# A change to a kernel

A Trainium2 kernel in raw Bass. Each change is traced through the code before it is run; then its result is given, and at the end why.

## The inputs

From the reference program:

~~~python
D_MODEL = 1024
BATCH = 1
SEQ = 1024
DEPTH = 1
DEC_BATCH = 1
DEC_SEQ = 64
PAST_LEN = 128
CHUNK = 64
EPS = 1e-6
A_HEADS = 8
A_HEAD_DIM = 64
A_WIDTH = A_HEADS * A_HEAD_DIM
BAND_CHUNKS = 8
BAND_PAST = BAND_CHUNKS * CHUNK
BAND_LEN = BAND_PAST + CHUNK
REL_CLIP = 128
MASK_VALUE = -1e30
R_HEADS = 4
R_KEY_DIM = 128
R_VAL_DIM = 128
R_QK_WIDTH = R_HEADS * R_KEY_DIM
R_V_WIDTH = R_HEADS * R_VAL_DIM
ROPE_BASE = 10000.0
P_HEADS = 8
P_KEYS = 128
P_EXPERTS = P_KEYS * P_KEYS
P_QUERY_DIM = 256
P_HALF = P_QUERY_DIM // 2
P_TOPK = 16
P_TOKEN_BLOCK = 128
IN_SIZES = (A_WIDTH, A_WIDTH, A_WIDTH, R_QK_WIDTH, R_QK_WIDTH, R_V_WIDTH, R_V_WIDTH, D_MODEL, D_MODEL)
IN_WIDTH = sum(IN_SIZES)
kernel_name = "streaming_band_attn_retention_peer"
_drawn_inputs = setup_inputs
def setup_inputs(seed: int = 0) -> dict:
    key = jax.random.key(seed)
    ks = jax.random.split(key, 20)
    f32 = jnp.float32
    def nrm(k, shape, scale):
        return jax.random.normal(k, shape, f32) * scale
    rows = min(BAND_PAST, PAST_LEN)
    return {
        "x_prompt": nrm(ks[0], (BATCH, SEQ, D_MODEL), 1.0),
        "x_sample": nrm(ks[1], (DEC_BATCH, DEC_SEQ, D_MODEL), 1.0),
        "cache_attn_k": nrm(ks[2], (DEPTH, DEC_BATCH, rows, A_HEADS, A_HEAD_DIM), 1.0),
        "cache_attn_v": nrm(ks[3], (DEPTH, DEC_BATCH, rows, A_HEADS, A_HEAD_DIM), 1.0),
        "state_retention": nrm(ks[4], (DEPTH, DEC_BATCH, R_HEADS, R_KEY_DIM, R_VAL_DIM), 0.5),
        "mix_norm_g": 1.0 + nrm(ks[5], (DEPTH, D_MODEL), 0.02),
        "w_in": nrm(ks[6], (DEPTH, D_MODEL, IN_WIDTH), D_MODEL ** -0.5),
        "attn_q_norm_g": 1.0 + nrm(ks[7], (DEPTH, A_HEAD_DIM), 0.02),
        "attn_k_norm_g": 1.0 + nrm(ks[8], (DEPTH, A_HEAD_DIM), 0.02),
        "attn_rel_bias": nrm(ks[9], (DEPTH, A_HEADS, 2 * REL_CLIP + 1), 0.1),
        "ret_out_norm_g": 1.0 + nrm(ks[10], (DEPTH, R_HEADS, R_VAL_DIM), 0.02),
        "w_branch_attn": nrm(ks[11], (DEPTH, A_WIDTH, D_MODEL), A_WIDTH ** -0.5),
        "w_branch_ret": nrm(ks[12], (DEPTH, R_V_WIDTH, D_MODEL), R_V_WIDTH ** -0.5),
        "w_out": nrm(ks[13], (DEPTH, D_MODEL, D_MODEL), D_MODEL ** -0.5),
        "ffn_norm_g": 1.0 + nrm(ks[14], (DEPTH, D_MODEL), 0.02),
        "peer_w_query": nrm(ks[15], (DEPTH, D_MODEL, P_HEADS * P_QUERY_DIM), D_MODEL ** -0.5),
        "peer_sub_keys": nrm(ks[16], (DEPTH, P_HEADS, 2, P_KEYS, P_HALF), P_HALF ** -0.5),
        "peer_expert_u": nrm(ks[17], (DEPTH, P_EXPERTS, D_MODEL), D_MODEL ** -0.5),
        "peer_expert_v": nrm(ks[18], (DEPTH, P_EXPERTS, D_MODEL), P_HEADS ** -0.5),
    }
def setup_inputs(seed=0):
    import zlib
    import numpy as np
    out = dict(_drawn_inputs(seed))
    spreads = {}
    factors = {'attn_q_norm_g': 8.0,
     'attn_k_norm_g': 2.981,
     'attn_rel_bias': 3.928,
     'ret_out_norm_g': 3.522,
     'cache_attn_k': 8.0,
     'cache_attn_v': 8.0,
     'ffn_norm_g': 3.274}
    for name, (base, spread) in spreads.items():
        noise = np.random.default_rng([zlib.crc32(name.encode()), seed]).standard_normal(out[name].shape)
        drawn = base * np.exp(spread * noise) if base else spread * noise
        out[name] = jnp.asarray(drawn.astype(out[name].dtype))
    for name, factor in factors.items():
        out[name] = (out[name] * factor).astype(out[name].dtype)
    return out
~~~

## The kernel

This version passes the check below. Parts that the changes do not touch are left out, as marked.

~~~python
import math
from contextlib import ExitStack
import numpy as np
import concourse.bass as bass
from concourse import mybir
F32 = mybir.dt.float32
BF16 = mybir.dt.bfloat16
F32R = mybir.dt.float32r
U32 = mybir.dt.uint32
ALU = mybir.AluOpType
ACT = mybir.ActivationFunctionType
AX = mybir.AxisListType
# ... lines 13 to 27 left out
RH, RD = 4, 128
# ... lines 29 to 32 left out
PH, PK, TOPK = 8, 128, 16
# ... lines 34 to 41 left out
TD = TOK - S0
# ... lines 43 to 45 left out
def after(eng, sem, value):
    if not isinstance(value, int) or value > 0:
        eng.wait_ge(sem, value)
# ... lines 49 to 69 left out
def project(nc, d):
    NB = ZW // 512
    GR = 3
    GN = NT // GR
    with Stage(nc, "prj") as s:
# ... lines 75 to 77 left out
        half = s.sb("half", [P, GN])
# ... lines 79 to 120 left out
        def _(pool):
            nc.gpsimd.memset(half[:, :], -0.5).then_inc(half_set, 1)
            pool.wait_ge(half_set, 1)
            for g in range(GR):
                pool.wait_ge(mean_ready, g + 1)
                nc.gpsimd.tensor_tensor(rs[:, GN * g:GN * g + GN], ms[:, GN * g:GN * g + GN], half[:, :], ALU.pow).then_inc(rs_ready, 1)
# ... lines 127 to 181 left out
        def _(dve):
# ... lines 183 to 193 left out
            def low_h(g):
                for u in range(2 * GN):
                    i, c = GN * g + u // 2, u % 2
                    dve.wait_ge(hT_hi_ready, 2 * i + c + 1)
                    V.tensor_tensor(hT[1][:, 4 * c:4 * c + 4, i * P:(i + 1) * P], tp[:, u % 3, :].rearrange("p (k t) -> p k t", k=4),
                                    hT[0][:, 4 * c:4 * c + 4, i * P:(i + 1) * P].bitcast(F32), ALU.subtract).then_inc(hT_lo_ready, 1)
            def low_w(b, slot):
                for c in range(CH):
                    dve.wait_ge(w_hi_ready, CH * b + c + 1)
                    V.tensor_tensor(w_lo[:, slot, 2 * c:2 * c + 2, :], w_raw[:, c % 2, :, :],
                                    w_hi[:, slot, 2 * c:2 * c + 2, :].bitcast(F32), ALU.subtract).then_inc(w_lo_ready, 1)
# ... lines 205 to 255 left out
def mix(nc, d):
    with Stage(nc, "mix") as s:
# ... lines 258 to 292 left out
        half = s.sb("half", [P, 16])
# ... lines 294 to 297 left out
        S = s.pb("S", [P, 2, 1024])
# ... lines 299 to 435 left out
        def _(pool):
            nc.gpsimd.memset(half[:, :], -0.5).then_inc(halves_set, 1)
            pool.wait_ge(halves_set, 1)
            def prepare(m):
# ... lines 440 to 447 left out
                nc.gpsimd.tensor_tensor(qk_rs[:, :], qk_ms[:, :], half[:, :], ALU.pow).then_inc(qk_rs_ready, 1)
            def rotary(m):
# ... lines 450 to 457 left out
                for n, (a, ta, b, tb, op, out) in enumerate(((x1, cos, x2_, sin, ALU.subtract, rot[:, :, 0:RD // 2]),
# ... lines 459 to 465 left out
            def step(i, past):
# ... lines 467 to 482 left out
                if has(i):
                    pool.wait_ge(r_mean, i + 1)
                    nc.gpsimd.tensor_tensor(r_rs[:, :], r_ms[:, :], half[:, 0:RH], ALU.pow).then_inc(r_rs_ready, 1)
                if has(i - 1):
                    pool.wait_ge(f_mean, i)
                    nc.gpsimd.tensor_tensor(f_rs[:, :], f_ms[:, :], half[:, 0:1], ALU.pow).then_inc(f_rs_ready, 1)
# ... lines 489 to 495 left out
        def _(act):
# ... lines 497 to 512 left out
            def step(i, past):
# ... lines 514 to 531 left out
                def h2_halves(b):
                    if has(i - 2):
                        if b == 0 and has(i):
                            act.wait_ge(rotated, i + 1)
                        elif b == 0:
# ... lines 537 to 709 left out
        def _(pe):
# ... lines 711 to 734 left out
            def step(i, past):
# ... lines 736 to 787 left out
                def branch(n):
# ... lines 789 to 794 left out
                    elif n == 1 and has(i - 2):
                        pe.wait_ge(h2_out, 2 * (i - 2) + 1)
                    elif n == 1 and has(i):
                        pe.wait_ge(ret_out, i + 1)
                    elif n == 2:
# ... lines 800 to 802 left out
                        elif has(i):
                            pe.wait_ge(state_ready, RH * i + RH)
                    elif n == 3:
# ... lines 806 to 811 left out
                def turn_h2(b):
                    if has(i - 2):
# ... lines 814 to 817 left out
                        elif has(i):
                            pe.wait_ge(state_ready, RH * i + RH)
                        elif has(i - 1):
# ... lines 821 to 898 left out
def route(nc, d):
# ... lines 900 to 904 left out
    GW = GT * P
# ... lines 906 to 909 left out
    with Stage(nc, "rt") as s:
        wq = s.sb("wq", [P, KD, 2 * PH * PK])
        keys = s.sb("keys", [P, HC, PK])
        h2T = s.sb("h2T", [P, 2, KD, GW])
        qT = s.sb("qT", [P, 2, HC, GW])
        sc = s.sb("sc", [P, GT, HC, PK])
# ... lines 916 to 1007 left out
        def _(dve):
# ... lines 1009 to 1016 left out
            def tile(t, u, first=False):
# ... lines 1018 to 1069 left out
                V.tensor_tensor(shift[:, :, :], bv[:, :, :], bv[:, :, 0:1].broadcast_to([P, PH, TOPK]),
                                ALU.subtract).then_inc(shifted, 1)
# ... lines 1072 to 1098 left out
                V.tensor_tensor(ab[:, 1, :, :], place[:, 2, :, :], row[:, 2, :, :], ALU.subtract).then_inc(b_done, 1)
# ... lines 1100 to 1123 left out
                if isinstance(t, int) and t <= NS:
                    dve.wait_ge(out_ready, 2 * t + 1)
                    V.scalar_tensor_tensor(out=eid[:, :], in0=out[:, 0, :], scalar=float(PK), in1=out[:, 1, :],
# ... lines 1127 to 1144 left out
        def _(pe):
            pe.sem_inc(out_turned, 1)
            def queries(g, part):
                for hc in part:
# ... lines 1149 to 1153 left out
                    for k in range(KD):
                        n = len(GROUPS[g]) * P
                        last = nc.tensor.matmul(qp[:, hc % 3, 0:n], wq[:, k, hc * PK:(hc + 1) * PK], h2T[:, g % 2, k, 0:n],
                                                start=(k == 0), stop=(k == KD - 1))
                    last.then_inc(q_ready, 1)
            def scores(t):
                g, u, _ = beside(t)
                for hc in range(HC):
# ... lines 1162 to 1165 left out
                    last = nc.tensor.matmul(sp_[:, hc // 4, (hc % 4) * PK:(hc % 4 + 1) * PK], qT[:, g % 2, hc, u * P:(u + 1) * P],
# ... lines 1167 to 1186 left out
def spread(nc, d):
    B = 8
    BANKS = 4
    with Stage(nc, "spr") as s:
# ... lines 1191 to 1197 left out
        cols = s.sb("cols", [P, 2, B, P])
        g = s.sb("g", [P, 2, PK, P])
# ... lines 1200 to 1231 left out
        def _(dve):
# ... lines 1233 to 1238 left out
            def body(t, slot, pair, n):
                for q, step in steps(t, n):
# ... lines 1241 to 1247 left out
                    nc.vector.tensor_tensor(cols[:, q % 2, :, :], hot_j[:, q % 2, :, :].rearrange("p k b -> p b k"),
# ... lines 1249 to 1252 left out
        def _(pe):
            pe.sem_inc(spread_ready, FREE)
            def body(t, slot, pair, n):
                for q, step in steps(t, n):
# ... lines 1257 to 1259 left out
                    for b in range(B):
                        last = nc.tensor.matmul(gp[:, q % BANKS, b * P:(b + 1) * P], rows[:, q % 2, b, :], cols[:, q % 2, b, :],
# ... lines 1262 to 1284 left out
def experts(nc, d):
    NQ = PK // 2
    NG = 2
    GW = TD // NG
# ... lines 1289 to 1309 left out
    with Stage(nc, "exp") as s:
# ... lines 1311 to 1314 left out
        u = [s.sb("u_hi", [P, 2, KD * P], F32R), s.sb("u_lo", [P, 2, KD * P], F32R)]
        v = [s.sb("v_hi", [P, 4, D], F32R), s.sb("v_lo", [P, 4, D], F32R)]
        gt = s.sb("gt", [P, 2, TD])
        pr = s.sb("pr", [P, NG, GW])
        am = [s.sb("am_hi", [P, 2, 2, TD], F32R), s.sb("am_lo", [P, 2, 2, TD], F32R)]
        ring = s.sb("ring", [P, RING, D])
        own = s.sb("own", [P, 2, D])
        eid = s.sb("eid", [P, PICKS], U32)
        gate = s.sb("gate", [P, PICKS])
        dot = s.sb("dot", [P, PICKS])
        up = s.pb("up", [P, NG, 512])
        now = s.pb("now", [P, D])
        vp = s.pb("vp", [P, 4, 512])
        staged = acc[:, :, :].rearrange("p a b -> p (a b)").rearrange("p (k t) -> p k t", k=KD)
        names = """h2_in0 h2_in1 h2_in2 h2_in3 h2_hi_ready h2_lo_ready acc_in u_in0 u_in1 v_in0 v_in1 g_in0 g_in1
            u_hi_ready u_lo_ready v_hi_ready v_lo_ready up_ready gelu_ready prod_ready am_hi_ready am_lo_ready
            down_ready added y_stored eid_in gate_in own_in0 own_in1 taken dot_gelu weighed now_set now_out
            half_zeroed half_ready own_stored""".split()
        (h2_in0, h2_in1, h2_in2, h2_in3, h2_hi_ready, h2_lo_ready, acc_in, u_in0, u_in1, v_in0, v_in1, g_in0, g_in1,
         u_hi_ready, u_lo_ready, v_hi_ready, v_lo_ready, up_ready, gelu_ready, prod_ready, am_hi_ready, am_lo_ready,
         down_ready, added, y_stored, eid_in, gate_in, own_in0, own_in1, taken, dot_gelu, weighed, now_set, now_out,
         half_zeroed, half_ready, own_stored) = [s.sem(n) for n in names]
        u_in, v_in, g_in, own_in = (u_in0, u_in1), (v_in0, v_in1), (g_in0, g_in1), (own_in0, own_in1)
        h2_in = (h2_in0, h2_in1, h2_in2, h2_in3)
        row_in = [s.sem(f"row_in{r}") for r in range(RING)]
        block = s.block()
        def cols(g):
            return slice(g * GW, g * GW + GW)
        def own_loaded(p):
            return 16 * (p // 2 + 1) + (16 if p % 2 == 0 else 0)
        def load_picks(eng, out, src, sem):
            eng.dma_start(out[:, 0:N0].rearrange("p (t s) -> p t s", s=SLOTS),
                          src[0:NS, :, :].rearrange("t p s -> p t s")).then_inc(sem, 16)
            for c in range(2):
                eng.dma_start(out[HS * c:HS * c + HS, N0:PICKS], src[NS, 0:HS, HS * c:HS * c + HS]).then_inc(sem, 16)
        @block.sync
        def _(sp):
            load_picks(sp, eid, d["eid"], eid_in)
            for c in range(2):
                sp.dma_start(own[HS * c:HS * c + HS, 0, :], d["h2"][N0:N0 + HS, :]).then_inc(own_in[0], 16)
            def load(j, slot):
                after(sp, u_lo_ready, j - 1)
                sp.dma_start(u_raw[:, slot, :], d["u"][at(j, 1), :, :].rearrange("o p n -> p (o n)")).then_inc(u_in[slot], 16)
                after(sp, v_lo_ready, j - 1)
                sp.dma_start(v_raw[:, slot, :], d["v"].rearrange("(i j) e -> j i e", j=PK)[at(j, 1), :, :]
                             .rearrange("o i e -> i (o e)")).then_inc(v_in[slot], 16)
                after(sp, prod_ready, NG * j - 2)
                sp.dma_start(gt[:, slot, :], d["gates"][at(j, 1), :, :].rearrange("o i t -> i (o t)")).then_inc(g_in[slot], 16)
            load(0, 0)
            sp.dma_start(own[:, 1, :], d["h2"][0:P, :]).then_inc(own_in[1], 16)
            load(1, 1)
            load_picks(sp, gate, d["gate"], gate_in)
            sp.wait_ge(h2_lo_ready, KD)
            sp.dma_start(acc[:, :, :], d["x2"][S0:TOK, :].rearrange("(t p) e -> p t e", p=P)).then_inc(acc_in, 16)
            with sp.Fori(1, NQ) as q:
                load(2 * q, 0)
                load(2 * q + 1, 1)
            for t in range(NTD):
                sp.wait_ge(added, ND * (NQ - 1) + 2 * t + 2)
                if t < NTD - 1:
                    sp.dma_start(d["yp"][S0 + t * P:S0 + t * P + P, :], acc[:, t, :]).then_inc(y_stored, 16)
                else:
                    sp.dma_start(d["yp"][S0 + t * P:SEQ, :], acc[0:P - DEC, t, :]).then_inc(y_stored, 16)
                    sp.dma_start(d["ys"][:, :], acc[P - DEC:P, t, :]).then_inc(y_stored, 16)
            sp.wait_ge(y_stored, 16 * NTD + 16)
        @block.gpsimd
        def _(pool):
            def split_u(j):
                pool.wait_ge(u_hi_ready, j + 1)
                nc.gpsimd.tensor_tensor(u[1][:, j % 2, :], u_raw[:, j % 2, :], u[0][:, j % 2, :].bitcast(F32),
                                        ALU.subtract).then_inc(u_lo_ready, 1)
            def split_v(j):
                pool.wait_ge(v_hi_ready, j + 1)
                nc.gpsimd.tensor_tensor(v[1][:, j % 4, :], v_raw[:, j % 2, :], v[0][:, j % 4, :].bitcast(F32),
                                        ALU.subtract).then_inc(v_lo_ready, 1)
            def fetch(n):
                if n >= 2 * PICKS:
                    return
                after(pool, taken, n - RING + 1)
                c = column(n)
# ... lines 1395 to 1424 stand in the diff
            for k in range(0, KD, 2):
                act.dma_start(staged[:, k:k + 2, :], h2_v[:, k:k + 2, S0:TOK]).then_inc(h2_in[k // 2], 16)
            for k in range(KD):
                act.wait_ge(h2_in[k // 2], 16)
                nc.scalar.copy(h2[0][:, k, :], staged[:, k, :]).then_inc(h2_hi_ready, 1)
            def high_u(j, o, q):
                act.wait_ge(u_in[o], 16 * q + 16)
                after(act, up_ready, NG * j - 2)
                nc.scalar.copy(u[0][:, o, :], u_raw[:, o, :]).then_inc(u_hi_ready, 1)
            def high_v(j, slot, q):
                act.wait_ge(v_in[slot % 2], 16 * q + 16)
                after(act, down_ready, ND * (q - 1))
                nc.scalar.copy(v[0][:, slot, :], v_raw[:, slot % 2, :]).then_inc(v_hi_ready, 1)
            def gelu(j, g):
                act.wait_ge(up_ready, NG * j + g + 1)
                nc.scalar.activation(up[:, g, 0:GW], up[:, g, 0:GW], ACT.Gelu).then_inc(gelu_ready, 1)
            def high_am(j, g, half, o, q):
                act.wait_ge(prod_ready, NG * j + g + 1)
                after(act, down_ready, ND * (q - 1))
                nc.scalar.copy(am[0][:, half, o, cols(g)], pr[:, g, :]).then_inc(am_hi_ready, 1)
            def turn_over(q):
                p = phase_of(q)
                if q == FIRST[p] and p:
                    act.wait_ge(taken, START[p])
                    if p < NP_:
                        act.wait_ge(own_in[p % 2], own_loaded(p))
                        nc.scalar.copy(now[:, :], own[:, p % 2, :]).then_inc(now_set, 1)
                    elif p == NP_:
                        nc.scalar.activation(dot[:, :], dot[:, :], ACT.Gelu).then_inc(dot_gelu, 1)
                    elif p == NP_ + 1:
                        nc.scalar.copy(own[0:HS, 0, :], now[HS:P, :]).then_inc(now_out, 1)
                    else:
                        nc.scalar.copy(own[:, (p - 1) % 2, :], now[:, :]).then_inc(now_out, 1)
                if q == FIRST[p] + 1 and p == NP_ + 1:
                    act.wait_ge(half_ready, 1)
                    act.dma_start(d["yp"][N0:S0, :], own[0:HS, 0, :]).then_inc(own_stored, 16)
                elif q == FIRST[p] + 1 and p > NP_ + 1:
                    store(p - 1)
                elif q == FIRST[p] + 3 and 1 <= p < PHASES - 1:
                    r, t = p + 1, PARTS[(p + 1) % NP_][0]
                    if r <= NP_ + 1:
                        act.wait_ge(now_set, r - 1)
                    else:
                        act.wait_ge(own_stored, 16 * (r - NP_ - 1))
                    rows = P if t < NS else HS
                    act.dma_start(own[0:rows, r % 2, :], d["h2" if r < NP_ else "x2"][t * P:t * P + rows, :]
                                  ).then_inc(own_in[r % 2], 16)
            def store(p):
                t = PARTS[p % NP_][0]
                act.wait_ge(now_out, p - NP_ + 1)
                act.dma_start(d["yp"][t * P:t * P + P, :], own[:, p % 2, :]).then_inc(own_stored, 16)
            def step(q, half, first=False, next_u=True):
                if not first:
                    gelu(2 * q - 1, 1)
                    turn_over(q)
                high_u(2 * q + 1, 1, q)
                if not first:
                    high_am(2 * q - 1, 1, 1 - half, 1, q - 1)
                high_v(2 * q, 2 * half, q)
                gelu(2 * q, 0)
                high_am(2 * q, 0, half, 0, q)
                gelu(2 * q, 1)
                if next_u:
                    high_u(2 * q + 2, 0, q + 1)
                high_am(2 * q, 1, half, 0, q)
                gelu(2 * q + 1, 0)
                high_v(2 * q + 1, 2 * half + 1, q)
                high_am(2 * q + 1, 0, half, 1, q)
            high_u(0, 0, 0)
            act.wait_ge(own_in[0], 32)
            nc.scalar.copy(now[:, :], own[:, 0, :]).then_inc(now_set, 1)
            for q in range(NQ):
                step(q, q % 2, first=q == 0, next_u=q < NQ - 1)
            gelu(PK - 1, 1)
            high_am(PK - 1, 1, 1, 1, NQ - 1)
            act.wait_ge(taken, 2 * PICKS)
            nc.scalar.copy(own[:, (PHASES - 1) % 2, :], now[:, :]).then_inc(now_out, 1)
            store(PHASES - 1)
            act.wait_ge(own_stored, 16 * NP_)
        @block.vector
        def _(dve):
            V = nc.vector
            for k in range(KD):
                dve.wait_ge(h2_hi_ready, k + 1)
                V.tensor_tensor(h2[1][:, k, :], staged[:, k, :], h2[0][:, k, :].bitcast(F32), ALU.subtract).then_inc(h2_lo_ready, 1)
            def product(j, g):
# ... lines 1511 to 1523 stand in the diff
                if n == 0:
                    dve.wait_ge(acc_in, 16)
                dve.wait_ge(down_ready, n + 1)
                V.tensor_tensor(acc[:, t, c], acc[:, t, c], vp[:, n % 4, :], ALU.add).then_inc(added, 1)
            def begin(p):
                if p < NP_:
                    dve.wait_ge(now_set, p + 1)
                    return
                if p == NP_:
                    dve.wait_ge(half_zeroed, 1)
                else:
                    dve.wait_ge(now_out, p - NP_)
                if p == NP_ + 1:
                    V.tensor_tensor(own[0:HS, 0, :], own[0:HS, 0, :], now[0:HS, :], ALU.add).then_inc(half_ready, 1)
                    dve.wait_ge(half_ready, 1)
                dve.wait_ge(own_in[p % 2], own_loaded(p))
            def pick(n):
                r, c = n % RING, column(n)
                dve.wait_ge(row_in[r], 16 * (n // RING) + 16)
                if n in START:
                    begin(START.index(n))
                if n < PICKS:
                    V.tensor_tensor_reduce(out=ring[:, r, :], in0=now[:, :], in1=ring[:, r, :], scale=1.0, scalar=0.0,
                                           op0=ALU.mult, op1=ALU.add, accum_out=dot[:, c:c + 1]).then_inc(taken, 1)
                elif n in START:
                    V.scalar_tensor_tensor(out=now[:, :], in0=ring[:, r, :], scalar=dot[:, c:c + 1],
                                           in1=own[:, START.index(n) % 2, :], op0=ALU.mult, op1=ALU.add).then_inc(taken, 1)
                else:
                    dve.wait_ge(taken, n)
                    V.scalar_tensor_tensor(out=now[:, :], in0=ring[:, r, :], scalar=dot[:, c:c + 1], in1=now[:, :],
                                           op0=ALU.mult, op1=ALU.add).then_inc(taken, 1)
            def weigh():
                dve.wait_ge(gate_in, 48)
                dve.wait_ge(dot_gelu, 1)
                V.tensor_tensor(dot[:, :], dot[:, :], gate[:, :], ALU.mult).then_inc(weighed, 1)
                dve.wait_ge(weighed, 1)
            for q in range(NQ):
                left = list(picks_of(q))
                for m in range(ND):
                    if m == 0 and q:
                        product(2 * q - 1, 1)
                    elif m == 2:
                        product(2 * q, 0)
                    elif m == 4:
                        product(2 * q, 1)
                    elif m == 7:
# ... lines 1570 to 1583 stand in the diff
                        if left:
                            pick(left.pop(0))
# ... lines 1586 to 1593 stand in the diff
            def up_half(q, w):
                o, g, part = w // 4, w // 2 % 2, w % 2
                j = 2 * q + o
                if part == 0:
                    if g == 0:
                        pe.wait_ge(u_lo_ready, j + 1)
                    after(pe, prod_ready, NG * j + g - 1)
                for k in range(4 * part, 4 * part + 4):
                    if isinstance(q, int) and q == 0 and w < 2:
                        pe.wait_ge(h2_lo_ready, k + 1)
                    for n, (a, b) in enumerate(passes):
                        last = nc.tensor.matmul(up[:, g, 0:GW], u[a][:, o, k * P:(k + 1) * P], h2[b][:, k, cols(g)],
                                                start=(k == 0 and n == 0), stop=(k == KD - 1 and n == 2))
                if part == 1:
                    last.then_inc(up_ready, 1)
            def down_part(q, half, m):
                t, c = m // 2, slice(m % 2 * 512, m % 2 * 512 + 512)
                bank = (2 * (1 - half) + m) % 4
                if m == 0:
                    pe.wait_ge(v_lo_ready, 2 * q)
                    pe.wait_ge(am_lo_ready, 4 * q - 1)
                if m == 4:
                    pe.wait_ge(am_lo_ready, 4 * q)
                after(pe, added, ND * (q - 1) + m - 3)
                for o in range(2):
                    for n, (a, b) in enumerate(passes):
                        last = nc.tensor.matmul(vp[:, bank, :], am[b][:, 1 - half, o, t * P:t * P + P],
                                                v[a][:, 2 * (1 - half) + o, c], start=(o == 0 and n == 0), stop=(o == 1 and n == 2))
                last.then_inc(down_ready, 1)
            def step(q, half, up_=True, down=True):
                w = 0
                for m in range(ND):
                    if up_:
                        for _ in range(HALVES[m]):
                            up_half(q, w)
                            w += 1
                    if down:
                        down_part(q, half, m)
            step(0, 0, down=False)
            step(1, 1)
            with pe.Fori(1, NQ // 2) as pair:
                step(2 * pair, 0)
                step(2 * pair + 1, 1)
            step(NQ, 0, up_=False)
def consts():
    f = np.float32
    half = RD // 2
    pos = np.concatenate([np.arange(SEQ), PAST + np.arange(DEC), np.zeros(TPAD - TOK)]).astype(f)
    inv = f(10000.0) ** (-np.arange(half, dtype=f) / f(half))
    ang = pos[:, None] * inv[None, :]
    g = np.array([1.0 - 2.0 ** (-5.0 - h) for h in range(RH)])
    m, l = np.arange(P)[:, None], np.arange(P)[None, :]
    decay = np.where((l >= m)[:, None, :], g[None, :, None] ** np.maximum(l - m, 0)[:, None, :], 0.0)
    q_dec = np.broadcast_to(g[None, :, None] ** (np.arange(P) + 1.0)[None, None, :], (P, RH, P))
    j = np.arange(P)[:, None]
    k_dec = np.stack([g ** (P - 1.0 - j) * KSCALE,
                      np.where(j < DEC, g ** np.maximum(DEC - 1.0 - j, 0), 0.0) * KSCALE], axis=1)
    return {"ident": np.eye(P, dtype=f), "flip": np.eye(P, dtype=f)[::-1], "cs": np.stack([np.cos(ang), np.sin(ang)], axis=1),
            "decay": decay.astype(f), "q_dec": q_dec.astype(f), "k_dec": k_dec.astype(f)}
def layout(a):
    rel = np.pad(a["attn_rel_bias"][0], ((0, 0), (BAND + P - 1 - CLIP, BAND + P - 1 - CLIP)), mode="edge")[:, ::-1]
    rel = rel[:, :P - 1 + BAND + P]
    u = a["peer_expert_u"][0].reshape(PK, PK, KD, P)
    return {
        "x": np.concatenate([a["x_prompt"][0], a["x_sample"][0], np.zeros((TPAD - TOK, D), np.float32)]),
        "ck": a["cache_attn_k"][0, 0].reshape(P, AW), "cv": a["cache_attn_v"][0, 0].reshape(P, AW),
        "state": a["state_retention"][0, 0], "mix_g": a["mix_norm_g"][0], "w_in": a["w_in"][0],
        "q_g": a["attn_q_norm_g"][0], "k_g": a["attn_k_norm_g"][0], "rel": rel,
        "r_g": a["ret_out_norm_g"][0].reshape(RW), "w_a": a["w_branch_attn"][0], "w_r": a["w_branch_ret"][0],
        "w_o": a["w_out"][0], "f_g": a["ffn_norm_g"][0], "w_q": a["peer_w_query"][0],
        "keys": a["peer_sub_keys"][0].reshape(HC, PK, P).transpose(2, 0, 1),
        "u": u.transpose(1, 3, 2, 0).reshape(PK, P, KD * PK), "u_rows": a["peer_expert_u"][0],
        "v": a["peer_expert_v"][0],
    }
def program(nc, d):
    for name, shape in (("z", (TPAD, ZW)), ("x2", (TPAD, D)), ("h2T", (D, TPAD)), ("route", (P, 3, NTD * P)),
                        ("gates", (PK, PK, TD)), ("h2", (TPAD, D)), ("gate", (NS + 1, P, SLOTS))):
        d[name] = nc.dram_tensor(f"scratch_{name}", shape, F32, kind="Internal").ap()
    d["eid"] = nc.dram_tensor("scratch_eid", (NS + 1, P, SLOTS), U32, kind="Internal").ap()
    project(nc, d)
# ... lines 1674 to 1695 left out
~~~

## The check

Each version is built for the chip and then run in the instruction-level simulator with its race detector on. The run must end, and the outputs must be finite and agree with the reference within bounds. A version can fail by a data race, a semaphore race, a deadlock, NaN or inf, wrong values, a read of memory that it has not written, or a refusal by the build. The simulator fills memory that was never written with NaN and refuses most reads of bytes that still belong to an earlier tile. The race detector takes semaphore waits and drains, with what follows from them, as order. Queue order serves between TensorE's matmuls and transposes, except in the row-tile case below; on another engine it does not order a compute instruction's write after an earlier compute instruction's read, whatever the distance. It also counts as data races, when nothing orders them, two engines on one PSUM bank and 32-partition quadrant, reads included; two matmuls from different row tiles of one tiling mode into one bank and quadrant; and two Pool instructions in which different Q7 cores both read or both write the same 16 partitions, the cores being counted from each operand's start partition. A wait on an engine's compute instruction covers its earlier compute instructions. Most reads of SBUF or PSUM bytes last written under another tensor's name are refused, padding included.

## Change 1, to the kernel above

~~~diff
--- before.py
+++ after.py
@@ -1395,30 +1395,45 @@
                 nc.gpsimd.indirect_dma_start(
                     out=ring[:, n % RING, :], out_offset=None, in_=d["u_rows"] if n < PICKS else d["v"],
                     in_offset=bass.IndirectOffsetOnAxis(ap=eid[:, c:c + 1], axis=0)).then_inc(row_in[n % RING], 16)
+            def low_am(j, g):
+                pool.wait_ge(am_hi_ready, NG * j + g + 1)
+                half, o = j // 2 % 2, j % 2
+                nc.gpsimd.tensor_tensor(am[1][:, half, o, cols(g)], pr[:, g, :], am[0][:, half, o, cols(g)].bitcast(F32),
+                                        ALU.subtract).then_inc(am_lo_ready, 1)
             pool.wait_ge(eid_in, 48)
             for n in range(RING):
                 fetch(n)
             split_u(0)
             for q in range(NQ):
                 ahead = [n + RING for n in picks_of(q)]
+                for n in ahead[0:1]:
+                    fetch(n)
+                if q:
+                    low_am(2 * q - 1, 1)
                 split_u(2 * q + 1)
-                for n in ahead[0:4]:
+                for n in ahead[1:4]:
                     fetch(n)
                 split_v(2 * q)
-                for n in ahead[4:7]:
+                for n in ahead[4:6]:
                     fetch(n)
+                low_am(2 * q, 0)
+                for n in ahead[6:8]:
+                    fetch(n)
+                low_am(2 * q, 1)
                 if q + 1 < NQ:
                     split_u(2 * q + 2)
-                for n in ahead[7:11]:
+                for n in ahead[8:11]:
                     fetch(n)
                 split_v(2 * q + 1)
                 for n in ahead[11:]:
                     fetch(n)
+                low_am(2 * q + 1, 0)
                 if q == FIRST[NP_ - 1] + 1:
                     pool.wait_ge(now_set, NP_ - 1)
-                    pool.wait_ge(v_lo_ready, 2 * q + 2)
+                    pool.wait_ge(am_lo_ready, 4 * q + 3)
                     nc.gpsimd.memset(own[HS:P, 0, :], 0.0).then_inc(half_zeroed, 1)
                     pool.wait_ge(half_zeroed, 1)
+            low_am(PK - 1, 1)
         @block.scalar
         def _(act):
             h2_v = d["h2T"].rearrange("(k p) t -> p k t", p=P)
@@ -1511,13 +1526,8 @@
                 if g == 0:
                     dve.wait_ge(g_in[j % 2], 16 * (j // 2) + 16)
                 dve.wait_ge(gelu_ready, NG * j + g + 1)
-                after(dve, am_hi_ready, NG * j + g - 1)
+                after(dve, am_lo_ready, NG * j + g - 1)
                 V.tensor_tensor(pr[:, g, :], up[:, g, 0:GW], gt[:, j % 2, cols(g)], ALU.mult).then_inc(prod_ready, 1)
-            def low_am(j, g):
-                dve.wait_ge(am_hi_ready, NG * j + g + 1)
-                half, o = j // 2 % 2, j % 2
-                V.tensor_tensor(am[1][:, half, o, cols(g)], pr[:, g, :], am[0][:, half, o, cols(g)].bitcast(F32), ALU.subtract
-                                ).then_inc(am_lo_ready, 1)
             def add(q, m):
                 n = ND * (q - 1) + m
                 t, c = m // 2, slice(m % 2 * 512, m % 2 * 512 + 512)
@@ -1570,14 +1580,6 @@
                         product(2 * q + 1, 0)
                     if q:
                         add(q, m)
-                    if m == 1 and q:
-                        low_am(2 * q - 1, 1)
-                    elif m == 3:
-                        low_am(2 * q, 0)
-                    elif m == 5:
-                        low_am(2 * q, 1)
-                    elif m == 8:
-                        low_am(2 * q + 1, 0)
                     if q == FIRST[NP_] and m == 1:
                         weigh()
                     for _ in range((LATE if q in FIRST[1:] else BETWEEN)[m]):
@@ -1586,8 +1588,6 @@
             product(PK - 1, 1)
             for m in range(ND):
                 add(NQ, m)
-                if m == 1:
-                    low_am(PK - 1, 1)
         @block.tensor
         def _(pe):
             passes = ((0, 0), (0, 1), (1, 0))
~~~

### Trace

1. The diff, hunk by hunk.
- Hunk 1: `low_am` is defined on Pool. It waits on `am_hi_ready`, reads `pr` and `am[0]`, writes `am[1]` and increments `am_lo_ready`. Four calls per `q` and one after the loop are placed among `fetch`, `split_u` and `split_v`. The `ahead` slices are recut. The wait before the `memset` of `own[HS:P, 0, :]` moves from `v_lo_ready` to `am_lo_ready`.
- Hunk 2: `product` on DVE waits on `am_lo_ready` instead of `am_hi_ready`; DVE's `low_am` is deleted.
- Hunks 3 and 4: DVE's calls to `low_am` are deleted, with their `am_hi_ready` waits.

2. Operands. `pr`, `am[0]` and `am[1]` come from `s.sb`, so none is in PSUM, which the Trainium skill, GPSIMD Engine Reference, bars to Pool. All three span partitions 0 to 127 from partition 0, so each Q7 core reads and writes its own 16 partitions. Input `pr` is written by `product` and `am[0]` by `high_am`, under those names. The printed lines do not hold the builder's rule for an `F32R` output on Pool; the operand form (F32, F32 bitcast, F32R out) is that of `split_v` on this engine, here with a column slice.

3. Fetch coverage. The slices 0:1, 1:4, 4:6, 6:8, 8:11 and 11: cover `ahead` once each, in rising order. Each `row_in[n % RING]` count is unchanged.

4. Count of `am_lo_ready`. With NG = 2 and NQ = 64, index `2j+g`. At q=0: (0,0), (0,1), (1,0) give 1, 2, 3. At q=1: (1,1) gives 4, then 5, 6, 7. After trip q the value is 4q+3; q=63 ends at 255 and `low_am(127, 1)` gives 256. Each call brings the value to 2j+g+1. PE waits `4 * q - 1` and `4 * q`: at q=1, 3 and 4, which are (1,0) and (1,1); at q=64, 255 and 256. Pool is the only incrementer, so each value has one meaning.

5. Read of `pr[:, g]` and `am[0]` by `low_am(j, g)`. `pool.wait_ge(am_hi_ready, NG * j + g + 1)` follows ACT's copy, which followed `act.wait_ge(prod_ready, NG * j + g + 1)`. Both writes are complete.

6. Can `product(j, g)` overwrite `pr[:, g]` under a reader? It waits `am_lo_ready >= 2j+g-1`, which is `low_am(j-1, g)` (2(j-1)+g+1). For (1,0) that is 1, for (1,1) it is 2, for (127,1) it is 254. For j=0 the values -1 and 0 are skipped by `after`. ACT's read of the same bytes precedes `low_am(j-1, g)` through its `am_hi_ready` wait, so both readers are covered.

7. Can `low_am` overwrite `am[1][:, half, o]` under PE? For j=2q or 2q+1 the earlier readers are `down_part(q-1)`, reading half `1 - (q-1) % 2`, equal to q % 2. `high_am` waits `down_ready >= ND * (q - 1)`; downs begin at step 1, so this is the end of step q-1. `low_am` waits on that `high_am`. Closed through the chain. `product` in turn precedes the next `high_am`, whose overwrite of `am[0]` two trips later follows PE downs that waited on `am_lo_ready`.

8. Removed waits on DVE. The deleted `am_hi_ready` waits told DVE of ACT's progress. Did they guard PSUM? `up` is touched by DVE only after `gelu_ready`, and the next gelu on that bank follows PE's `prod_ready` wait. `now` is reached after `now_set` or `now_out` in `begin`, and ACT reaches it after `taken >= START[p]`. `dot` is read after `dot_gelu`. At p = NP_+1 `begin` waits `now_out >= 1` before its add. For `now_set` phases, ACT writes `now` after `taken`. These waits stand independently of `low_am`.

9. The `memset`. The preceding Pool instruction is now `low_am(2q+1, 0)`, value 4q+3, and the wait matches. It covers the earlier `split_v(2q+1)`. The following `half_zeroed` wait is kept. The `memset` starts at partition HS, so its cores differ from the neighbours', and both sides are fenced.

10. Deadlock: each Pool wait must rest only on work that needs earlier Pool instructions. Pool order in trip q: fetch a0, low(2q-1,1), su(2q+1), a1-3, sv(2q), a4-5, low(2q,0), a6-7, low(2q,1), su(2q+2), a8-10, sv(2q+1), rest, low(2q+1,0). `fetch(n+RING)` waits `taken >= n+1`, the pick of trip q. ACT order: gelu(2q-1,1), turn_over, hu(2q+1), ham(2q-1,1), hv(2q), gelu and ham(2q,0), gelu(2q,1), hu(2q+2), ham(2q,1), gelu(2q+1,0), hv(2q+1), ham(2q+1,0).

11. Fetch a0 now comes before low(2q-1,1). Pick 0 of trip q sits on DVE at the first m with a nonzero count. `product(2q-1,1)` at m=0 needs value 4q-2, `product(2q,0)` at m=2 needs 4q-1; both come from trip q-1. `product(2q,1)` at m=4 needs 4q, which is low(2q-1,1). PE's `down_part` at m=4 needs 4q as well. So pick 0 must stand at m <= 3. In the earlier code su(2q+1) preceded every fetch; now it follows a0, and `up_half` w=4 waits on it. Whether w=4 falls after pick 0 depends on `HALVES`, `BETWEEN` and `LATE`, whose lines are left out.

12. `product(2q+1,0)` at m=7 needs 4q+1, low(2q,0), which follows a5: picks 0 to 5 must stand at m <= 6. The earlier order required picks 0 to 3 before sv(2q) and 0 to 6 before su(2q+2). Next, `product(2q+1,1)` at m=0 of trip q+1 needs 4q+2, after a7, whose picks all lie in trip q. `product(2q+2,0)` at m=2 of trip q+1 needs 4q+3, after all fetches of trip q; PE's m=0 down needs the same. Those picks need adds and downs of step q, which wait on 4q-1, 4q and `v_lo_ready >= 2q` only. No cycle arises there.

13. Phase turns. Pick START[p] waits on ACT's `turn_over(q)`, which follows gelu(2q-1,1) and `taken >= START[p]`; none of this needs trip q of Pool if START[p] is pick 0 of that trip. low(2q-1,1) needs ham(2q-1,1), behind `turn_over` and hu(2q+1), which needs `up_ready >= 4q` and the load after `u_lo_ready >= 2q`, both from trip q-1. On `LATE` trips the picks start later; a first pick at m >= 4, or fewer than six by m=6, would close a cycle through steps 11 and 12. The values of `LATE` are not printed.

14. low(2q,1) needs ham(2q,1), behind hu(2q+2), which needs `up_ready >= 4q+2` and a load after `u_lo_ready >= 2q+1`, su(2q) of trip q-1. low(2q+1,0) needs up(2q+1,0), after su(2q+1), and hv(2q+1), whose load follows `v_lo_ready >= 2q`. All come earlier. Tail: `low_am(127,1)` follows ACT's last `high_am`, after `product(127,1)`, which needs 254, given in trip 63.

15. Weighing. The printed lines show no unordered access and matching semaphore counts. The open point is a possible deadlock from pick placement on `LATE` trips, decided by unprinted tables. The riskiest new access is the overwrite of `pr[:, g]` against Pool's read, closed by `after(dve, am_lo_ready, NG * j + g - 1)`. The forecast is a pass, with deadlock the next most likely result.

Verdict before the run: it passes the check (chance of passing: 66 in 100).

### Result

The version passed the check. It also gave the right result on a Trainium2 chip.

## Why change 1 passed

A near version failed with a data race:

~~~text
RaceCondition: Serialization hazard (Pool instruction with Q7 core 4 writing SBUF partitions 64-79 then Pool instruction with Q7 core 0 writing SBUF partitions 64-79): the earlier instruction is Pool instruction #687 and engine Pool is only synchronized with Pool instructions through #683 when the current instruction issues; two Q7 cores both reading, or both writing, the same 16 SBUF partitions at the same time can corrupt data and hang the Pool engine (seen on trn2 hardware). Make the Pool engine wait for the earlier instruction's completion before it issues the current one.
Earlier instruction:
[cut]
~~~

From that version to this one:

~~~diff
--- before.py
+++ after.py
@@ -1431,5 +1431,5 @@
                 if q == FIRST[NP_ - 1] + 1:
                     pool.wait_ge(now_set, NP_ - 1)
-                    pool.wait_ge(v_lo_ready, 2 * q + 2)
+                    pool.wait_ge(am_lo_ready, 4 * q + 3)
                     nc.gpsimd.memset(own[HS:P, 0, :], 0.0).then_inc(half_zeroed, 1)
                     pool.wait_ge(half_zeroed, 1)
~~~

The most fragile place is `nc.gpsimd.memset(own[HS:P, 0, :], 0.0)`. The deciding rule comes from the message: two Q7 cores must not both write the same 16 partitions at once. Cores are counted from the operand's start partition. The Trainium skill, GPSIMD Engine Reference, adds that consecutive Pool instructions are no barrier between cores.

The message names ids, not lines. The code fixes them. The later instruction is the `memset`, which issues directly behind the one wait that differs and whose output starts at `HS`, so its core 0 writes partitions 64-79 (`HS` is 64: ACT copies `now[HS:P, :]` into `own[0:HS, 0, :]`, so `HS` is half of the 128 partitions). The earlier one, #687, is `low_am(2 * q + 1, 0)`, the only Pool compute between `split_v(2 * q + 1)` and the `memset`, whose output `am[1]` starts at partition 0, so core 4 writes 64-79. The tensors differ, but the partitions are the same.

In the original kernel `split_v(2 * q + 1)` was the last Pool compute before the `memset`, and `pool.wait_ge(v_lo_ready, 2 * q + 2)` fenced it. The change places `low_am(2 * q + 1, 0)` after `split_v`. The old wait then stops short, which fits "only synchronized ... through #683".

`pool.wait_ge(am_lo_ready, 4 * q + 3)` closes the gap. `low_am(j, g)` brings the count to 2j+g+1, which is 4q+3 for j = 2q+1 and g = 0. `pool.wait_ge(half_zeroed, 1)` fences the next Pool instruction. The near version on a chip: not run.

The trace in hindsight. Step 9 held the deciding line and count, 4q+3. Step 15 ranked the `pr` overwrite as riskiest; the near run failed at the fence of step 9, and dropping the `pr` wait was not run.

Step 12 is false in "wait on 4q-1, 4q and `v_lo_ready >= 2q` only". `down_part` also waits on `added`, and it shares the PE queue with `up_half`, which waits on `prod_ready` and on `u_lo_ready` up to 2q+2, given in trip q.

Steps 11 to 13 rested on the left-out `HALVES`, `BETWEEN`, `LATE`, `START` and `picks_of`; step 9 used `HS`, whose definition is left out but whose value follows from the printed copy. The result settles their deadlock doubt and step 2's doubt about the `F32R` slice on Pool.

To carry over. When a compute instruction is added to the Pool queue next to one whose operand starts at another partition, check that the fence between them (a wait or an explicit drain) covers the new neighbour, not only the former neighbour.
